# A change to a kernel

A Trainium2 kernel in Tile. Each change is traced through the code before it is run; then its result is given, and at the end why.

## The inputs

From the reference program:

~~~python
D_MODEL = 2048
BATCH = 1
SEQ = 256
DEPTH = 2
MOBA_WIDTH = D_MODEL // 2
MOBA_HEAD_DIM = 64
MOBA_HEADS = MOBA_WIDTH // MOBA_HEAD_DIM
MOBA_BLOCK = 256
MOBA_TOPK = 3
MOBA_Q_CHUNK = 16
ROPE_THETA = 500000.0
ROPE_DIM = MOBA_HEAD_DIM // 4
GMLP_WIDTH = D_MODEL - MOBA_WIDTH
GMLP_CHUNK = 128
GMLP_GROUP_DIM = 128
GMLP_GROUPS = GMLP_WIDTH // GMLP_GROUP_DIM
GMLP_LN_EPS = 1e-5
EVEN_IN_WIDTH = 3 * MOBA_WIDTH + 2 * GMLP_WIDTH
RWKV_HEAD_DIM = 64
RWKV_HEADS = D_MODEL // RWKV_HEAD_DIM
DECAY_LORA = 96
AAA_LORA = 96
MV_LORA = 64
GATE_LORA = 256
RWKV_GN_EPS = 64e-5
D_FF = ((8 * D_MODEL // 3 + 255) // 256) * 256
CONV_WIDTH = 3
NORM_EPS = 1e-6
N_EVEN = (DEPTH + 1) // 2
N_ODD = DEPTH // 2
N_VRES = max(N_ODD - 1, 0)
kernel_name = 'hybrid_moba_gmlp_rwkv7_convffn'
_first_inputs = setup_inputs
_narrow_inputs = setup_inputs
~~~

The reference program's inputs, by name, type and shape:

~~~text
x: float32 [1, 256, 2048]
mix_norm_g: float32 [2, 2048]
ffn_norm_g: float32 [2, 2048]
final_norm_g: float32 [2048]
even_w_in: float32 [1, 2048, 5120]
even_w_out: float32 [1, 2048, 2048]
sgu_ln_g: float32 [1, 1024]
sgu_ln_b: float32 [1, 1024]
sgu_w: float32 [1, 8, 128, 128]
sgu_b: float32 [1, 8, 128]
rwkv_mu: float32 [1, 6, 2048]
rwkv_w_rkv: float32 [1, 3, 2048, 2048]
rwkv_w_o: float32 [1, 2048, 2048]
rwkv_w0: float32 [1, 2048]
rwkv_w1: float32 [1, 2048, 96]
rwkv_w2: float32 [1, 96, 2048]
rwkv_a0: float32 [1, 2048]
rwkv_a1: float32 [1, 2048, 96]
rwkv_a2: float32 [1, 96, 2048]
rwkv_g1: float32 [1, 2048, 256]
rwkv_g2: float32 [1, 256, 2048]
rwkv_k_k: float32 [1, 2048]
rwkv_k_a: float32 [1, 2048]
rwkv_r_k: float32 [1, 2048]
rwkv_gn_g: float32 [1, 2048]
rwkv_gn_b: float32 [1, 2048]
rwkv_v0: float32 [0, 2048]
rwkv_v1: float32 [0, 2048, 64]
rwkv_v2: float32 [0, 64, 2048]
ffn_w_up: float32 [2, 2048, 11264]
ffn_conv_w: float32 [2, 3, 5632]
ffn_conv_b: float32 [2, 5632]
ffn_w_down: float32 [2, 5632, 2048]
~~~

## The kernel

This version passes the check below. Parts that the changes do not touch are left out, as marked.

~~~python
import math
from contextlib import ExitStack
import numpy as np
import concourse.bass as bass
import concourse.tile as tile
from concourse import bass_utils, bacc, mybir
from concourse._compat import with_exitstack
F32 = mybir.dt.float32
F32R = mybir.dt.float32r
AF = mybir.ActivationFunctionType
ALU = mybir.AluOpType
AX = mybir.AxisListType
PSUM = bass.MemoryType.PSUM
P = 128
D = 2048
S = 256
KT = D // P
DFF = 5632
FT = DFF // P
NEG = -1.0e30
VEC = {}
def _vec_layout():
    off = 0
    for name, n in (("mix0", 16), ("ffn0", 16), ("mix1", 16), ("ffn1", 16), ("fin", 16),
                    ("mu", 96), ("w0", 16), ("a0", 16), ("kk", 16), ("ka", 16), ("rk", 16),
                    ("gnb", 16), ("cw0", 132), ("cb0", 44), ("cw1", 132), ("cb1", 44)):
        VEC[name] = off
        off += n
    return off
NVEC = _vec_layout()
CST = {"ident": 0, "cos": 128, "sin": 384, "amask": 640, "tril": 1024}
NCST = 1024 + 128
LEVELS = (2, 4, 8, 16)
CSR = {"aq": 0, "m1": 256, "eye": 288, "lev": 320, "par": 384, "sel": 386, "rst": 388}
NCSR = 388 + 4 * 65
DEC = math.exp(-0.5) / 2
KO = 12
BANKS = {"pd": 2, "pa": 1, "sc": 3}
class Trunk:
    def __init__(self, ctx, tc, a):
        self.ctx, self.tc, self.nc, self.a = ctx, tc, tc.nc, a
        nc = self.nc
        self.const = ctx.enter_context(tc.tile_pool(name="const", bufs=1))
        self.xpool = ctx.enter_context(tc.tile_pool(name="xpool", bufs=1))
        self.wpool = ctx.enter_context(tc.tile_pool(name="wpool", bufs=1))
        self.spool = ctx.enter_context(tc.tile_pool(name="spool", bufs=1))
        self.ps = ctx.enter_context(tc.tile_pool(name="ps", bufs=1, space=PSUM))
        self.turn = 0
        self.x2 = [self.xpool.tile([P, 2, S], F32, name=f"x{k}") for k in range(KT // 2)]
        self.x = [self.x2[k // 2][:, k % 2] for k in range(KT)]
        self.vec = self.const.tile([P, NVEC], F32, name="vec")
        nc.sync.dma_start(self.vec[:, 0:16], a["vec"][:, 0:16])
        self.ident = self.const.tile([P, 128], F32, name="ident")
        self.mean_col = self.const.tile([P, 1], F32, name="mean_col")
        nc.gpsimd.memset(self.mean_col, 1.0 / D)
        warm = self.spool.tile([P, 1], F32, name="warm")
        nc.scalar.activation(warm, self.mean_col, AF.Gelu)
        self.mhalf = self.const.tile([P, 16], F32, name="mhalf")
        nc.gpsimd.memset(self.mhalf, -0.5)
    def bank(self, tag):
        return self.ps.tile([P, 512], F32, name=tag, bufs=BANKS[tag])
    def twin(self):
        return self.ps.tile([P, 2, 512], F32, name="pp")
    def dense_bank(self):
        self.turn += 1
        if self.turn % 4 < 2:
            return self.bank("pd")
        if self.turn % 4 == 2:
            self.two = self.twin()
        return self.two[:, self.turn % 2]
    def v(self, name, i=0, n=1):
        o = VEC[name] + i
        return self.vec[:, o:o + n]
    def load_w(self, src, n, np_=P):
        nc = self.nc
        raw = self.wpool.tile([P, 1024], F32, name="w_raw", bufs=4)
        if isinstance(src, list):
            n *= len(src)
            for i, s in enumerate(src):
                nc.sync.dma_start(raw[:np_, i * s.shape[-1]:(i + 1) * s.shape[-1]], s)
        else:
            nc.sync.dma_start(raw[:np_, :n], src)
        hi = self.wpool.tile([P, 1024], F32R, name="w_hi", bufs=3)
        lo = self.wpool.tile([P, 1024], F32R, name="w_lo", bufs=3)
        halves = [(slice(None, np_), slice(j, min(j + 512, n))) for j in range(0, n, 512)]
        for h in halves:
            nc.scalar.copy(hi[h], raw[h])
        for h in halves:
            nc.vector.tensor_sub(lo[h], raw[h], hi[h])
        return hi, lo
    def feed(self, blocks, pieces):
        nc = self.nc
        for src in blocks:
            n = src.shape[-1]
            raw = self.wpool.tile([P, 1024], F32, name="w_raw", bufs=4)
            nc.sync.dma_start(raw[:, :n], src)
            hi = self.wpool.tile([P, 1024], F32R, name="w_hi", bufs=3)
            lo = self.wpool.tile([P, 1024], F32R, name="w_lo", bufs=3)
            self.fed.append((hi, lo))
            for j in range(0, n, 512):
                e = min(j + 512, n)
                nc.scalar.copy(hi[:, j:e], raw[:, j:e])
                yield
            for j in range(0, n, pieces):
                nc.vector.tensor_sub(lo[:, j:j + pieces], raw[:, j:j + pieces], hi[:, j:j + pieces])
                yield
    def dense_f(self, xc, o, sub=2, n=None):
        nc = self.nc
        n = n or len(xc)
        for k in range(n):
            if k % 8 == 0:
                kn = min(8, n - k)
                self.fneed += (kn + 3) // 4
            if k % sub == 0:
                self.fneed += 1
                while self.fdone < self.fneed + AHEAD and next(self.feeder, self) is not self:
                    self.fdone += 1
                if k % 8 == 0:
                    hi, lo = self.fed.pop(0)
            j = k % 8 * P
            h, l = hi[:, j:j + P], lo[:, j:j + P]
            if k < n - 1:
                nc.tensor.matmul(o, h, xc[k], start=k == 0, stop=False)
            nc.tensor.matmul(o[:, 0:S], l, xc[k][:, 0:S], start=False, stop=False)
            if k == n - 1:
                nc.tensor.matmul(o, h, xc[k], start=False, stop=True)
            if (k + 1) % sub == 0:
                yield
    def dense_ag(self, src, xc, ps, mw=P, sub=None, n=None):
        nc = self.nc
        n = n or len(xc)
        w = mw * len(ps)
        step = 1024 // w
        load = lambda k0: self.load_w(src[:, k0 * w:min(k0 + step, n) * w], (min(k0 + step, n) - k0) * w)
        nxt = load(0)
        for k0 in range(0, n, step):
            kn = min(step, n - k0)
            hi, lo = nxt
            for k in range(k0, k0 + kn):
                if k == k0 + kn - 1 and k0 + kn < n:
                    nxt = load(k0 + kn)
                for i, o in enumerate(ps):
# ... lines 143 to 153 left out
                    if k == n - 1:
                        nc.tensor.matmul(o, h, xc[k], start=False, stop=True)
                if sub and (k + 1) % sub == 0:
                    yield
    def dense_a(self, src, xc, mw=P, ms=1, two=True):
        ps = [self.dense_bank()[:mw, 0:S * (1 + two)] for _ in range(ms)]
        for _ in self.dense_ag(src, xc, ps, mw):
            pass
        return ps
    def fold(self, out, o):
        t = self.spool.tile([P, S], F32, name="half", bufs=2)[:o.shape[0]]
        self.nc.scalar.copy(t, o[:, S:2 * S])
        self.nc.vector.tensor_add(out, o[:, 0:S], t)
    def accumulate(self, m, o):
        for h in range(0, o.shape[-1], S):
            self.nc.vector.tensor_add(self.x[m], o[:, h:h + S], self.x[m])
    def dense_bg(self, src, xc, ps, pre=lambda k: None, one=0):
        nc = self.nc
        n = KT
        def load(k0):
            pre(k0)
            cut = 1 if k0 < one else 2
            return [self.load_w(src[:, k * 512:(k + cut) * 512], 512 * cut) for k in range(k0, k0 + 2, cut)]
        nxt = load(0)
        for k0 in range(0, n, 2):
            cut = 1 if k0 < one else 2
            ws = nxt
            for k in (k0, k0 + 1):
                if k == k0 and k0 + 2 < n:
                    nxt = load(k0 + 2)
                j = (k - k0) % cut * 512
# ... lines 185 to 192 left out
    def dense_b(self, src, xc, pre=lambda k: None, one=0):
        ps = [self.dense_bank() for _ in range(2)]
        for _ in self.dense_bg(src, xc, ps, pre, one):
            pass
        return ps
    def norm_begin(self, g, pool, tag):
        self.ng = g
        self.nacc = None
        self.nxc = []
        self.npool, self.ntag = pool, tag
    def norm_square(self, k):
        nc = self.nc
        sq = self.spool.tile([P, S], F32, name="sq", bufs=2)
        nc.scalar.activation(sq, self.x[k], AF.Square)
        if k == KT - 1:
            self.nlast = sq
        elif k == 0:
            self.nacc = self.spool.tile([P, S], F32, name="sqacc")
            nc.gpsimd.tensor_scalar_add(self.nacc, sq, KT * 1e-6)
        else:
            nc.gpsimd.tensor_add(self.nacc, self.nacc, sq)
    def norm_gain(self, k):
        nc = self.nc
        x, g = self.x[k], self.v(self.ng, k)
        if self.ng == "fin":
            if k % 2 == 0:
                self.nxc.append(self.npool.tile([P, 2, S], F32, name=self.ntag))
            nc.scalar.activation(self.nxc[-1][:, k % 2], x, AF.Identity, scale=g)
        elif self.npool is not None:
            t = self.npool.tile([P, 2 * S], F32R, name=self.ntag)
# ... lines 223 to 226 left out
    def norm_feed(self, k):
        self.norm_square(k)
        self.norm_gain(k)
    def rsqrt_cols(self, out, src, eps):
        t = self.spool.tile([P, 16], F32, name="rs_tmp", bufs=2)
        n = out.shape[-1]
        self.nc.gpsimd.tensor_scalar_add(t[:, :n], src, eps)
        self.nc.gpsimd.tensor_tensor(out, t[:, :n], self.mhalf[:, :n], op=ALU.pow)
    def norm_end(self):
        nc = self.nc
# ... lines 237 to 241 left out
        self.rcol = self.spool.tile([P, 2], F32, name="rcol", bufs=2)
        ms = self.spool.tile([P, 2], F32, name="ms", bufs=2)
        nc.vector.tensor_copy(ms, ps[:, 0:2])
        nc.gpsimd.tensor_tensor(self.rcol, ms, self.mhalf[:, 0:2], op=ALU.pow)
        self.rb = self.spool.tile([P, S], F32, name="rb", bufs=1)
        pb = self.bank("pa")
# ... lines 248 to 253 left out
    def split(self, t, src):
        nc = self.nc
        hi, lo = t[:, 0:S], t[:, S:2 * S]
        if len(src.shape) == 3:
            hi, lo = (z.rearrange("p (c t) -> p c t", c=2) for z in (hi, lo))
        nc.scalar.copy(hi, src)
        nc.vector.tensor_sub(lo, src, hi)
    def residual(self, w, xc, ms=1):
        for m in range(0, KT, ms):
            for i, o in enumerate(self.dense_a(w[m // ms], xc, ms=ms, two=len(xc) >= KT and m < KT - 1)):
                self.accumulate(m + i, o)
                self.norm_feed(m + i)
    def first(self, k):
        self.nc.sync.dma_start(self.x2[k // 2], self.a["xT"][k // 2])
        for i in (k, k + 1):
            self.norm_gain(i)
    def even(self, xcp, ypool, ytag):
        nc, a = self.nc, self.a
        yc = [ypool.tile([P, 2 * S], F32R, name=ytag) for _ in range(KT)]
        with self.tc.tile_pool(name="even", bufs=1) as ev:
            self.norm_begin("mix0", xcp, "xc")
            xc = self.nxc
            ps0 = self.dense_b(a["w_evb"][0], xc, self.first, 2)
            for k in range(KT):
                self.norm_square(k)
            nc.sync.dma_start(self.ident, a["cst"][:, 0:128])
            lnb = ev.tile([P, 3, 1024], F32, name="lnb")
            c2 = ev.tile([P, NCST - 128], F32, name="cst2")
            wsT = ev.tile([P, 8, P], F32, name="wsT")
            cc = lambda n, w: c2[:, CST[n] - 128:CST[n] - 128 + w]
            def gains(b):
                cs = slice(512 * b, 512 * b + 512)
                nc.sync.dma_start(lnb[:, 0:2, cs], a["sgu_vec"][:, 0:2, cs].to_broadcast([P, 2, 512]))
            gains(0)
            def consts(k):
                if k == 6:
                    gains(1)
                elif k == 8:
                    nc.sync.dma_start(lnb[:, 2], a["sgu_vec"][:, 2].to_broadcast([P, 1024]))
                elif k == 10:
                    nc.sync.dma_start(wsT, a["sgu_wT"])
                elif k == 12:
                    nc.sync.dma_start(c2, a["cst"][:, 128:NCST])
                elif k == 14:
                    nc.sync.dma_start(self.vec[:, 16:NVEC], a["vec"][:, 16:NVEC])
            self.norm_end()
            vn = ev.tile([P, 2, 1024], F32, name="vn")
            for b in range(2):
                ps = ps0 if b == 0 else self.dense_b(a["w_evb"][b], xc, consts)
                for t in range(2):
                    gv = ev.tile([P, 4, P], F32, name="gv", bufs=2)
                    nc.scalar.activation(gv.rearrange("p a b -> p (a b)"), ps[t], AF.Gelu,
                                         scale=self.rcol[:, t:t + 1])
                    st = ev.tile([P, 4, 6], F32, name="st", bufs=2)
                    mv = ev.tile([P, 4, 2], F32, name="mv", bufs=2)
                    rs = ev.tile([P, 4], F32, name="rs", bufs=2)
# ... lines 310 to 320 left out
            wm = ev.tile([P, 8, P], F32, name="wm")
            nc.vector.tensor_mul(wm, wsT, cc("tril", P).unsqueeze(1).to_broadcast([P, 8, P]))
            for g in range(8):
                o, = self.dense_a(a["w_eva"][g], xc)
                u = ev.tile([P, S], F32, name="u", bufs=2)
                self.fold(u, o)
                nc.gpsimd.tensor_mul(u, u, self.rb)
                nc.scalar.activation(u, u, AF.Gelu)
                pm = self.bank("pa")
# ... lines 330 to 332 left out
                mx = ev.tile([P, 2, P], F32, name="mx", bufs=2)
                nc.vector.tensor_add(mx, pm[:, 0:S].rearrange("p (c t) -> p c t", c=2),
                                     lnb[:, 2, g * P:(g + 1) * P].unsqueeze(1).to_broadcast([P, 2, P]))
                nc.vector.tensor_mul(u, u, mx.rearrange("p c t -> p (c t)"))
                self.split(yc[8 + g], u)
            vt = ev.tile([P, 2, 1024], F32, name="vt")
            for b in range(2):
# ... lines 340 to 343 left out
            w = dict(vt=vt, xc=xc, cc=cc, qs=[ev.tile([P, S], F32, name=f"qs{i}") for i in range(2)])
            for n in ("cos", "sin"):
                w[n] = ev.tile([P, S], F32, name=n)
                nc.gpsimd.tensor_mul(w[n], cc(n, S), self.rb)
            for p in range(10):
                heads = self.heads_in(p, ev, w) if p < 8 else iter(())
                lead(heads, RL)
                weave((self.heads_values(p - 2, ev, w, yc), 3) if p >= 2 else (iter(()), 1),
                      (self.heads_scores(p - 1, ev, w), 4) if 1 <= p < 9 else (iter(()), 1),
                      (heads, 18 - RL))
        return yc[8:] + yc[:8]
    def heads_in(self, p, ev, w):
        nc = self.nc
        q = ev.tile([P, 2, S], F32, name="qk", bufs=3)
        for i in range(2):
            o = self.dense_bank()
            for k, _ in enumerate(self.dense_ag(self.a["w_eva"][8 + 2 * p + i], w["xc"], [o], sub=2)):
                if i and k == 4:
                    nc.vector.tensor_add(q[:, 0], q[:, 0], w["qs"][0])
                yield
            raw = ev.tile([P, S], F32, name="qraw", bufs=2)
            self.fold(raw, o)
            u = ev.tile([P, S], F32, name="qu", bufs=2)
# ... lines 367 to 373 left out
    def heads_scores(self, p, ev, w):
# ... lines 375 to 386 left out
        for h in range(2):
            e = ev.tile([P, 384], F32, name="e", bufs=4)
# ... lines 389 to 392 left out
        for e in es:
            mx = ev.tile([P, 4], F32, name="smx", bufs=4)
# ... lines 395 to 403 left out
    def heads_values(self, p, ev, w, yc):
# ... lines 405 to 408 left out
        for n, (e, mx) in zip(("pa", "sc"), zip(*w.pop(p))):
            rc = ev.tile([P, 2], F32, name="src", bufs=2)
# ... lines 411 to 416 left out
            pT = ev.tile([P, 384], F32, name="pT", bufs=2)
# ... lines 418 to 425 left out
        yield
        self.split(yc[p], po[:, 0:S])
    def ffn(self, l):
        nc, a = self.nc, self.a
        xc, hc = self.nxc, []
        with self.tc.tile_pool(name=f"ffn{l}", bufs=1) as fp:
            for j in range(FT):
# ... lines 433 to 435 left out
                gt = fp.tile([P, 2 + S], F32, name="gt", bufs=2)
                nc.gpsimd.memset(gt[:, 0:2], 0.0)
                self.fold(gt[:, 2:2 + S], og)
                nc.gpsimd.tensor_mul(gt[:, 2:2 + S], gt[:, 2:2 + S], self.rb)
                cv = fp.tile([P, S], F32, name="cv", bufs=2)
                nc.vector.tensor_scalar(cv, gt[:, 0:S], self.v(f"cw{l}", j), self.v(f"cb{l}", j),
# ... lines 442 to 446 left out
                sg = fp.tile([P, S], F32, name="sg", bufs=2)
                nc.scalar.activation(sg, cv, AF.Silu)
                up = fp.tile([P, S], F32, name="up", bufs=2)
                self.fold(up, ou)
                nc.gpsimd.tensor_mul(up, up, self.rb)
                nc.gpsimd.tensor_mul(up, up, sg)
                t = fp.tile([P, 2 * S], F32R, name="hc", bufs=FT)
                self.split(t, up)
# ... lines 455 to 458 left out
    def final(self, out):
        nc = self.nc
        for k, t in enumerate(self.nxc):
            for h in ((0, 1), (1, 2)) if k == 0 else ((0, 2),):
                e, rb = (nc.gpsimd, self.rb) if k % 3 == 2 else (nc.vector, self.pb)
                v = t[:, h[0]:h[1]]
                e.tensor_mul(v, v, rb.unsqueeze(1).to_broadcast([P, h[1] - h[0], S]))
                nc.sync.dma_start(out[k, :, h[0]:h[1]], v)
    def rwkv(self, xcp):
        nc, a, tc = self.nc, self.a, self.tc
        with ExitStack() as es:
            rp = es.enter_context(tc.tile_pool(name="rw", bufs=1))
            mp = es.enter_context(tc.tile_pool(name="rwm", bufs=16))
            cr = rp.tile([P, NCSR], F32, name="csr")
            nc.scalar.dma_start(cr, a["csr"])
            self.cc = lambda n, w, o=0: cr[:, CSR[n] + o:CSR[n] + o + w]
            hv = rp.tile([P, 4, 16], F32, name="hv")
# ... lines 476 to 480 left out
            vt = rp.tile([P, 2, D], F32, name="vt")
            tl = [rp.tile([P, 2 * S], F32R, name=f"tl{i}") for i in range(2)]
            sg = [rp.tile([P, 2 * S], F32R, name=f"sg{i}") for i in range(2)]
            with tc.tile_pool(name="rwh", bufs=1) as hp:
                hd, xv = [], []
                om = hp.tile([P, 16], F32, name="om")
                nc.vector.tensor_scalar(om, self.v("mu", 48, 16), -1.0, 1.0, op0=ALU.mult, op1=ALU.add)
                def spread(t, m):
                    nc.scalar.copy(t[:, 0:S], m)
                    nc.vector.tensor_sub(t[:, S:2 * S], m, t[:, 0:S])
                for k in range(KT):
                    t = hp.tile([P, 2 * S + 1], F32, name=f"hd{k}")
                    nc.gpsimd.memset(t[:, 0:1], 0.0)
                    hd.append(t)
                def first():
                    for k in range(KT):
# ... lines 497 to 499 left out
                        m = hp.tile([P, S], F32, name="mix", bufs=3)
# ... lines 501 to 503 left out
                        t = xcp.tile([P, 2 * S], F32R, name="xc")
# ... lines 505 to 507 left out
                def mix(i, k, pool, tag, bufs):
                    d = hd[k]
                    if i == 1:
                        nc.vector.tensor_sub(d[:, S + 1:2 * S + 1], d[:, 0:S], d[:, 1:S + 1])
                    m = pool.tile([P, S], F32, name=tag, bufs=bufs)
                    nc.vector.scalar_tensor_tensor(m, d[:, S + 1:2 * S + 1], self.v("mu", 16 * i + k),
                                                   d[:, 1:S + 1], op0=ALU.mult, op1=ALU.add)
                    return m
                def mixes(i, out, pool, tag):
                    for k in range(KT):
                        t = pool.tile([P, 2 * S], F32R, name=tag)
                        spread(t, mix(i, k, hp, "mix", 3))
                        out.append(t)
                        yield
                def value(b):
                    ps = [self.dense_bank() for _ in range(2)]
                    yield from self.dense_bg(a["w_v1"][b], xv, ps)
                    for t in range(2):
                        nc.scalar.copy(vt[:, t, b * 512:(b + 1) * 512], ps[t])
                    yield
                def lora(i, src, mw, ms, post):
# ... lines 529 to 534 left out
                    for k in range(KT):
                        if k % step == 0:
                            n = min(step, KT - k) * w
                            raw = self.wpool.tile([P, 1024], F32, name="w_raw", bufs=4)
                            nc.sync.dma_start(raw[:, :n], src[:, k * w:k * w + n])
                        for j in ms_:
                            c = k % step * w + j * mw
                            nc.tensor.matmul(ps[j], raw[:, c:c + mw], xc[k], start=k == 0, stop=k == KT - 1)
                        if k % 4 == 3:
                            for q in range(k + LA - 3, min(k + LA + 1, KT)):
                                xc.append(mix(i, q, hp, "mv", LA))
                                yield
                    post(ps)
                    yield
                def post_w(ps):
                    m = hp.tile([P, S], F32, name="mix", bufs=3)
                    nc.scalar.activation(m[:96], ps[0], AF.Tanh)
                    self.split(tl[0][:96], m[:96])
                def post_a(ps):
                    self.split(tl[1][:96], ps[0])
                def post_g(ps):
                    for i, o in enumerate(ps):
                        m = hp.tile([P, S], F32, name="mix", bufs=3)
                        nc.scalar.activation(m, o, AF.Tanh, scale=0.5)
                        nc.vector.tensor_scalar(m, m, 0.5, 0.5, op0=ALU.mult, op1=ALU.add)
                        self.split(sg[i], m)
# ... lines 561 to 565 left out
                f = first()
                lead(f, 4)
                v0 = value(0)
                for k in range(8):
                    lead(f, 2)
                    lead(v0, 1)
                    if k >= 4:
                        lead(lw, 1)
                weave((v0, 1), (value(1), 9), (lw, 17 - 4), (take(mk, 8), 8))
                weave((value(2), 9), (la, 17), (mk, 8))
                v3 = value(3)
                lead(v3, 1)
                weave((v3, 8), (lg, 17), (mr, MR))
            w = dict(xk=xk, xr=xr, vt=vt, tl=tl, sg=sg)
            with tc.tile_pool(name="rws", bufs=1) as sp:
                yc = []
                def part(n, end=KO):
                    for p in range(len(yc), min(len(yc) + n, end)):
                        t = mp.tile([P, 2 * S], F32R, name="mx")
                        self.split(t, vt[:, :, p * P:(p + 1) * P])
                        yc.append(t)
                def early(m0, m1):
                    for m in range(m0, m1):
                        o = self.bank("pd")
                        yield from self.dense_f(yc, o)
                        self.accumulate(m, o)
                blocks = [a[n][m][:, j:min(j + 1024, w_)] for n, m_, w_ in (("w_kr", 32, D), ("w_o1", KT, KO * P))
                          for m in range(m_) for j in range(0, w_, 1024)]
                self.fed, self.fneed, self.fdone = [], 0, 0
                self.feeder = self.feed(blocks, 2 * P)
                for j in range(9):
                    chain = self.quad(j - 1, sp, w) if j else iter(())
                    tail = self.quad_tail(j - 2, sp, w) if j > 1 else iter(())
                    if j == 8:
                        part(KO)
                        chain = chained(chain, self.quad_tail(7, sp, w))
                        drive(chain, tail, early(0, KT), KT * KO // 2)
                    else:
                        drive(chain, tail, self.quad_in(j, sp, w, part if j == 7 else None), 34)
            part(KT, KT)
            self.norm_begin("ffn1", xcp, "xc")
            self.residual(a["w_o1b"], yc[KO:], 2)
    def mm3(self, o, wh, wl, t, start, stop):
        xh, xl = t[:, 0:S], t[:, S:2 * S]
        k = wh.shape[0]
        self.nc.tensor.matmul(o, wh, xh[:k], start=start, stop=False)
        self.nc.tensor.matmul(o, wh, xl[:k], start=False, stop=False)
        self.nc.tensor.matmul(o, wl, xh[:k], start=False, stop=stop)
    def quad_in(self, j, sp, w, part):
        nc, a, cc, hv = self.nc, self.a, self.cc, self.hv
        tt, act = nc.vector.tensor_tensor, nc.scalar.activation
        c4 = lambda t: t.rearrange("p (c t) -> p c t", c=4)
        flat = lambda t: t.rearrange("p c t -> p (c t)")
        d = dict(E=sp.tile([P, 2, 4, 65], F32, name="E"), Ei=sp.tile([P, 2, 4, 65], F32, name="Ei"),
                 fs=sp.tile([P, 2, 3], F32, name="fs", bufs=2), kk=sp.tile([P, 2, S], F32, name="kkt"),
                 kp=sp.tile([P, 2, S], F32, name="kp"), ta=sp.tile([P, 2, S], F32, name="ta"),
                 n8=sp.tile([P, 2, 2, 4], F32, name="n8", bufs=2), n4=sp.tile([P, 2, 4], F32, name="n4", bufs=2),
                 ar=sp.tile([P, 2, 2, 4, 64], F32, name="ar", bufs=2))
        for z in range(2):
            p = 2 * j + z
            pk = self.bank("pd")
            dk = self.dense_f(w["xk"], pk)
            wh, wl = self.load_w(a["w_l2"][p, :, 0:2 * P], 2 * P)
            yield from take(dk, 3 if z == 0 else 1)
            pz = self.bank("pa")
            for i in range(2):
                self.mm3(pz[:, i * S:(i + 1) * S], wh[:96, i * P:(i + 1) * P], wl[:96, i * P:(i + 1) * P],
                         w["tl"][i], True, True)
            th = sp.tile([P, 4, 65], F32, name="th")
            nc.gpsimd.memset(th[:, :, 0:1], 0.0)
            act(th[:, :, 1:65], c4(pz[:, 0:S]), AF.Tanh, scale=0.5, bias=hv[:, 0, p:p + 1])
            ta = d["ta"][:, z]
            act(ta, pz[:, S:2 * S], AF.Tanh, scale=0.5, bias=hv[:, 1, p:p + 1])
            yield from take(dk, 1)
            nc.vector.tensor_scalar_add(th[:, :, 1:65], th[:, :, 1:65], 1.0)
            cs = sp.tile([P, 4, 65], F32, name="cs")
            nc.vector.tensor_tensor_scan(flat(cs), cc("rst", 260), flat(th), 0.0, op0=ALU.mult, op1=ALU.add)
            yield from take(dk, 1)
            tt(th, cs, cs[:, :, 32:33].to_broadcast([P, 4, 65]), op=ALU.subtract)
            E, Ei = d["E"][:, z], d["Ei"][:, z]
            act(flat(E), flat(th), AF.Exp, scale=-DEC)
            act(flat(Ei), flat(th), AF.Exp, scale=DEC)
            yield from take(dk, 1)
            tt(d["fs"][:, z], E[:, 0:3, 64], Ei[:, 1:4, 0], op=ALU.mult)
            kp = d["kp"][:, z]
            nc.vector.tensor_scalar(kp, ta, hv[:, 2, p:p + 1], hv[:, 3, p:p + 1], op0=ALU.mult, op1=ALU.add)
            nc.vector.tensor_scalar(ta, ta, 0.5, 0.5, op0=ALU.mult, op1=ALU.add)
            nc.gpsimd.tensor_mul(c4(ta), c4(ta), Ei[:, :, 1:65])
            yield from dk
            pr = self.bank("pd")
            dr = self.dense_f(w["xr"], pr)
            yield from take(dr, 1)
            kk = d["kk"][:, z]
            sq = sp.tile([P, S], F32, name="ksq")
            kr = sp.tile([P, S], F32, name="kr", bufs=2)
            self.fold(kr, pk)
            act(kk, kr, AF.Copy, scale=self.v("kk", p))
            act(sq, kr, AF.Square, scale=self.v("kk", p))
            nc.gpsimd.tensor_mul(kp, kr, kp)
            for _ in dr:
                if part and z:
                    part(2)
                yield
            ge = lambda t: t.rearrange("p (g e) t -> p g e t", e=2)
            rr = sp.tile([P, S], F32, name="kr", bufs=2)
            self.fold(rr, pr)
            tt(d["ar"][:, z, :, 0::3], ge(c4(rr)), ge(E)[:, :, :, 1:65], op=ALU.mult)
            nc.vector.scalar_tensor_tensor(rr, rr, self.v("rk", p), kp, op0=ALU.mult, op1=ALU.mult)
            if z == 0:
                w["sums"] = lambda: self.sums((sq, rr), d, 0)
# ... lines 676 to 679 left out
            if z == 0:
                w["sums"]()
    def sums(self, ts, d, z):
        nc = self.nc
        pb = self.bank("sc")
        for i, t in enumerate(ts):
            for c in range(2):
                nc.tensor.transpose(pb[:, i * S + c * P:i * S + (c + 1) * P], t[:, c * P:(c + 1) * P], self.ident)
        nc.vector.tensor_reduce(d["n8"][:, z].rearrange("p i n -> p (i n)"),
                                pb.rearrange("p (n t) -> p n t", t=64), axis=AX.X, op=ALU.add)
        n4 = d["n4"][:, z]
        nc.gpsimd.tensor_scalar_max(n4, d["n8"][:, z, 0], 1e-24)
        nc.gpsimd.tensor_tensor(n4, n4, self.mhalf[:, 0:4], op=ALU.pow)
    def quad(self, j, sp, w):
        nc, a, cc, vt = self.nc, self.a, self.cc, w["vt"]
        mm, tt = nc.tensor.matmul, nc.vector.tensor_tensor
        Q = range(2)
        hs = [slice(0, 64), slice(64, 128)]
        qs = [slice(32 * q, 32 * q + 32) for q in range(4)]
        c2 = lambda t: t.rearrange("p (c t) -> p c t", c=2)
        flat = lambda t: t.rearrange("p a t -> p (a t)")
        d = w[j]
        ar4 = [d["ar"][:, z].rearrange("p g (e a) t -> p (g e) (a t)", e=2) for z in Q]
        bk = sp.tile([P, 4, 256], F32, name="bk", tag="bkuv")
        pn = self.bank("sc")
        for z in Q:
            for c in range(2):
                for h in range(2):
                    mm(pn[hs[h], z * S + c * P:z * S + (c + 1) * P],
                       d["n4"][:, z, 2 * c + h:2 * c + h + 1].to_broadcast([P, 64]), self.ident,
                       start=True, stop=True)
        kp4 = d["kp"].rearrange("p z (c e t) -> p (z c) e t", c=2, e=2)
        Ei4 = d["Ei"].rearrange("p z (c e) t -> p (z c) e t", e=2)
        for e in range(2):
            nc.gpsimd.tensor_mul(bk[:, :, 192 * e:192 * e + 64], kp4[:, :, e], Ei4[:, :, e, 1:65])
        yield 1
        k2 = flat(d["kk"])
        tt(k2, k2, pn, op=ALU.mult)
        tt(bk[:, :, 64:192], d["ta"].rearrange("p z (c t) -> p (z c) t", c=2),
           d["kk"].rearrange("p z (c t) -> p (z c) t", c=2), op=ALU.mult)
        tt(d["ar"].rearrange("p z g a t -> p (z g) a t")[:, :, 1:3],
           d["kk"].rearrange("p z (g e t) -> p (z g) e t", g=2, e=2),
           d["E"].rearrange("p z (g e) t -> p (z g) e t", e=2)[:, :, :, 0:64], op=ALU.mult)
        yield 2
        AQ = sp.tile([P, 8, 2, P], F32, name="AQ")
        bk4 = [bk[:, 2 * z:2 * z + 2].rearrange("p c (e n) -> p (c e) n", e=2) for z in Q]
        for z in Q:
            if z:
                pp = self.twin()
            pqs = [pp[:, h] if z else self.bank("sc") for h in range(2)]
            for c in range(4):
                for h in range(2):
                    mm(pqs[h][:, c * P:(c + 1) * P], bk4[z][hs[h], c], ar4[z][hs[h], c], start=True, stop=True)
            for h in range(2):
                i = 4 * z + 2 * h
                tt(AQ[:, i:i + 2].rearrange("p i e t -> p i (e t)"), c2(pqs[h]),
                   cc("aq", 2 * P).unsqueeze(1).to_broadcast([P, 2, 2 * P]), op=ALU.mult)
        yield 2.5
        X = sp.tile([P, 8, 32], F32, name="X")
        Z = sp.tile([P, 8, 32], F32, name="Z")
        AT = lambda q, t: AQ[qs[q], :, 1 - q // 2, 32 * (t + q // 2 * 2):32 * (t + q // 2 * 2) + 32]
        for q in range(4):
            (nc.vector if q % 2 else nc.gpsimd).tensor_mul(
                Z[qs[q]], AT(q, q % 2), cc("m1", 32)[qs[q]].unsqueeze(1).to_broadcast([32, 8, 32]))
        tm = sp.tile([P, 2, 3, P], F32, name="tm")
        pts = [self.bank("sc") for _ in Q]
        for z in Q:
            for c in range(3):
                nc.tensor.transpose(pts[z][:, c * P:(c + 1) * P], bk4[z][:, c], self.ident)
            nc.scalar.copy(flat(tm[:, z]), pts[z][:, 0:384])
        tt(Z, Z, cc("eye", 32).unsqueeze(1).to_broadcast([P, 8, 32]), op=ALU.add)
        nc.vector.transpose(flat(X), flat(Z))
        yield 2.5
        for li, b in enumerate(LEVELS):
            fh = lambda t: t.rearrange("p (n two b) -> p n two b", two=2, b=b)[:, :, 0, :]
            pp = self.twin()
            py, pu = pp[:, 0], pp[:, 1]
            for i in range(8):
                for q in range(4):
                    mm(py[qs[q], i * 16:(i + 1) * 16], AT(q, q % 2)[:, i], fh(X[qs[q], i]), start=True, stop=True)
            Y = sp.tile([P, 8, 16], F32, name="Y")
            tt(Y, py[:, 0:128].rearrange("p (i n) -> p i n", i=8),
               cc("lev", 16, 16 * li).unsqueeze(1).to_broadcast([P, 8, 16]), op=ALU.mult)
            yield 1
            for i in range(8):
                for q in range(4):
                    mm(pu[qs[q], i * 16:(i + 1) * 16], Z[qs[q], i], Y[qs[q], i], start=True, stop=True)
            xf = X.rearrange("p i (n two b) -> p (i n) two b", two=2, b=b)[:, :, 0, :]
            tt(xf, pu[:, 0:128].rearrange("p (m b) -> p m b", b=b), xf, op=ALU.add)
            nc.vector.transpose(flat(Z), flat(X))
            yield 1.3
        Z6 = sp.tile([P, 8, 2, 32], F32, name="Z6")
        for i in range(2):
            nc.gpsimd.tensor_mul(Z6[:, :, i], Z, cc("par", 1, i).unsqueeze(2).to_broadcast([P, 8, 32]))
        pp = self.twin()
        py, pu = pp[:, 0], pp[:, 1]
        for i in range(8):
            for q in (0, 2):
                mm(py[qs[q + 1], i * 32:(i + 1) * 32], AT(q, 1)[:, i], X[qs[q], i], start=True, stop=True)
        Y3 = sp.tile([P, 8, 32], F32, name="Y3", tag="Yg")
        nc.vector.tensor_scalar_mul(flat(Y3)[qs[1]], py[qs[1], 0:S], -1.0)
        nc.scalar.mul(flat(Y3)[qs[3]], py[qs[3], 0:S], -1.0)
        vq = vt[:, :, 2 * j * P:2 * (j + 1) * P]
        UV = sp.tile([P, 2, 4, P], F32, name="UV", tag="bkuv")
        for e in range(2):
            nc.gpsimd.tensor_copy(UV[hs[e], :, e::2], vq[hs[e]].rearrange("p c (z n) -> p z c n", z=2))
        yield 1
        for i in range(8):
            for q in (0, 2):
                mm(pu[qs[q], i * 32:(i + 1) * 32], Y3[qs[q + 1], i], Z[qs[q + 1], i], start=True, stop=True)
        nc.vector.tensor_copy(Z6[qs[0], :, 1], pu[qs[0], 0:S].rearrange("p (i n) -> p i n", i=8))
        nc.scalar.copy(Z6[qs[2], :, 1], pu[qs[2], 0:S].rearrange("p (i n) -> p i n", i=8))
        Z = Z6.rearrange("p i two n -> p i (two n)")
        gng = sp.tile([P, 2, P], F32, name="gng", tag="Yg")
        nc.sync.dma_start(gng.rearrange("p z n -> p (z n)"),
                          a["gn_g"][:, 2 * j * P:2 * (j + 1) * P].to_broadcast([P, S]))
        on = sp.tile([P, 2, 4, 64], F32, name="on")
        bv = sp.tile([P, 2, 4, 64], F32, name="bv")
        on2 = on.rearrange("p z (c h) n -> p z c (h n)", c=2)
        s6 = sp.tile([P, 2, 4, 6], F32, name="s6")
        mv = sp.tile([P, 8, 2], F32, name="mv4")
        d.update(gng=gng, on=on, on2=on2, bv=bv, mv=mv)
        yield 1
        fss = sp.tile([P, 3, 4], F32, name="fss")
        for h in range(2):
            nc.gpsimd.tensor_mul(fss[:, :, h::2].rearrange("p c z -> p z c"), d["fs"],
                                 cc("sel", 1, h).unsqueeze(2).to_broadcast([P, 2, 3]))
        po = self.twin()
        for c in range(4):
# ... lines 809 to 816 left out
            for z in Q:
                for h in range(2):
                    mm(pc[hu, z, h * 64:h * 64 + 64], AQ[hv, 4 * z + 2 * h + g, e, 64 * (1 - e):64 * (2 - e)],
                       uh(z, h)[hv], start=c == 0, stop=c == 0 or h == 1)
            R = sp.tile([P, 2, P], F32, name="R", tag="Rg")
            nc.scalar.copy(R[hu], pc[hu])
            if c == 1:
                for z in Q:
                    nc.gpsimd.tensor_mul(bv[:, z].rearrange("p (c h) n -> p c h n", c=2),
                                         vq[:, :, z * P:(z + 1) * P].rearrange("p c (h n) -> p c h n", h=2),
                                         d["n8"][:, z, 1].rearrange("p (c h) -> p c h", c=2).unsqueeze(3)
# ... lines 828 to 842 left out
            for z in Q:
                for h in range(2):
                    mm(pc[hv, z, h * 64:h * 64 + 64], AQ[:, 4 * z + 2 * h + g, e, 64 * e:64 * e + 64], uh(z, h),
                       start=c == 0, stop=c == 0 or h == 1)
            if c < 3:
                sn = pU[:, :, P:P + 64]
                if c:
                    sn = sp.tile([P, 2, 64], F32, name="sr")
                    tt(sn, sr, pU[:, :, P:P + 64], op=ALU.add)
                st = sp.tile([P, 4, 64], F32, name="st")
                tt(st.rearrange("p (z h) n -> p z h n", z=2), sn.unsqueeze(2).to_broadcast([P, 2, 2, 64]),
                   fss[:, c].rearrange("p (z h) -> p z h", z=2).unsqueeze(3).to_broadcast([P, 2, 2, 64]), op=ALU.mult)
                if c < 2:
                    sr = sp.tile([P, 2, 64], F32, name="srs")
# ... lines 857 to 861 left out
    def moments(self, d, s6, g):
        for z in range(2):
            for h in range(2):
                i = 2 * g + h
                self.nc.vector.bn_stats(s6[:, z, i], d["on"][:, z, i])
                self.nc.vector.bn_aggr(d["mv"][:, 4 * z + i], s6[:, z, i])
    def quad_tail(self, j, sp, w):
        nc, a, vt, d = self.nc, self.a, w["vt"], w.pop(j)
        c2 = lambda t: t.rearrange("p (c t) -> p c t", c=2)
        on, on2, bv, mv, gng = (d[n] for n in ("on", "on2", "bv", "mv", "gng"))
        on8 = on.rearrange("p z i n -> p (z i) n")
        rs = sp.tile([P, 8], F32, name="rs4")
        self.rsqrt_cols(rs, mv[:, :, 1], 64e-5)
        mb = sp.tile([P, 8], F32, name="mb")
        nc.gpsimd.tensor_scalar_mul(mb, mv[:, :, 0], -1.0)
        nc.gpsimd.tensor_mul(mb, mb, rs)
        yield 1
        yield 1
        for i in range(8):
            nc.scalar.activation(on8[:, i], on8[:, i], AF.Identity, scale=rs[:, i:i + 1], bias=mb[:, i:i + 1])
            if i % 4 == 3:
                z = i // 4
                nc.gpsimd.tensor_mul(on2[:, z], on2[:, z], gng[:, z].unsqueeze(1).to_broadcast([P, 2, P]))
                nc.gpsimd.tensor_add(on[:, z], on[:, z], bv[:, z])
                yield 1
        yield 1
        wh2, wl2 = self.load_w([a["w_l2"][2 * j + z, :, 2 * P:4 * P] for z in range(2)], 2 * P)
        yield 1
        for z in range(2):
            p = 2 * j + z
            wh, wl = (t[:, 2 * z * P:2 * (z + 1) * P] for t in (wh2, wl2))
            pg = self.bank("sc")
            for i in range(2):
                self.mm3(pg[:, 0:S], wh[:, i * P:(i + 1) * P], wl[:, i * P:(i + 1) * P], w["sg"][i], i == 0, i == 1)
            g = sp.tile([P, S], F32, name="g", tag="Rg")
            nc.scalar.copy(g, pg[:, 0:S])
            for c in range(2):
                nc.tensor.transpose(pg[:, S + c * P:S + (c + 1) * P], on2[:, z, c], self.ident)
            nc.vector.scalar_tensor_tensor(vt[:, :, p * P:(p + 1) * P], c2(pg[:, S:2 * S]), self.v("gnb", p), c2(g),
                                           op0=ALU.add, op1=ALU.mult)
            yield 1
CW = 32.2
AHEAD = 5
RL = 5
LA, MR = 8, 14
def take(g, n):
    for _ in range(n):
        if next(g, g) is g:
            return
        yield
def lead(g, n):
    for _ in take(g, n):
        pass
def weave(*gens):
    live = [[g, n, 0] for g, n in gens]
    while live:
        e = min(live, key=lambda t: (t[2] + 0.5) / t[1])
        e[2] += 1
        if next(e[0], live) is live:
            live.remove(e)
def chained(*gens):
    for g in gens:
        yield from g
def drive(chain, side, fill, units):
    done = 0.0
    for wt in chain:
        next(side, None)
        done += wt * units / CW
        while done >= 1:
            next(fill, None)
            done -= 1
    for _ in chained(side, fill):
        pass
@with_exitstack
def tile_trunk(ctx: ExitStack, tc: tile.TileContext, a: dict, out):
    t = Trunk(ctx, tc, a)
    nc = t.nc
    with tc.tile_pool(name="xc", bufs=16) as xcp:
        t.xcp = xcp
        with tc.tile_pool(name="ye", bufs=16) as yp:
            yc = t.even(xcp, yp, "ye")
            t.norm_begin("ffn0", xcp, "xc")
            t.residual(a["w_out0"], yc)
        t.ffn(0)
        t.rwkv(xcp)
        t.ffn(1)
        t.final(out)
def _pack_a(w):
    k, m = w.shape
    return np.ascontiguousarray(
        w.reshape(k // P, P, m // P, P).transpose(2, 1, 0, 3).reshape(m // P, P, k))
def _pack_b(w):
    k, m = w.shape
    return np.ascontiguousarray(
        w.reshape(k // P, P, m // 512, 512).transpose(2, 1, 0, 3).reshape(m // 512, P, (k // P) * 512))
def _col(v):
    return np.asarray(v).reshape(-1, P).T
# ... lines 959 to 999 left out
def layout(x, mix_norm_g, ffn_norm_g, final_norm_g, even_w_in, even_w_out, sgu_ln_g, sgu_ln_b, sgu_w,
# ... lines 1001 to 1004 left out
    a = {}
    a["xT"] = np.ascontiguousarray(n(x)[0].T.reshape(KT // 2, 2, P, S).transpose(0, 2, 1, 3))
    mg, fg, mu = n(mix_norm_g), n(ffn_norm_g), n(rwkv_mu)[0]
    cw, cb = n(ffn_conv_w), n(ffn_conv_b)
# ... lines 1009 to 1018 left out
    perm = (np.arange(16)[:, None] * 64 + d).reshape(-1)
    qp, kp = _pack_a(q[:, perm]), _pack_a(k[:, perm])
    a["w_eva"] = np.concatenate([_pack_a(u), np.stack([qp, kp], 1).reshape(16, P, D)])
    a["w_evb"] = np.concatenate([_pack_b(vg), _pack_b(v)])
    wo = n(even_w_out)[0]
# ... lines 1024 to 1036 left out
    wo = n(rwkv_w_o)[0]
    a["w_o1"] = _pack_a(wo[:KO * P])
    a["w_o1b"] = np.ascontiguousarray(
        wo[KO * P:].reshape(KT - KO, P, 8, 256).transpose(2, 1, 0, 3).reshape(8, P, -1))
    nar = lambda t: np.ascontiguousarray(
        n(t)[0].reshape(KT, P, -1).transpose(1, 0, 2).reshape(P, -1))
    a["w_l1w"], a["w_l1a"] = nar(rwkv_w1), nar(rwkv_a1)
    a["w_l1g"] = nar(rwkv_g1)
# ... lines 1045 to 1051 left out
_RESULT = "out_0_dram"
def kernel(**inputs):
    arrays = layout(**inputs)
    nc = bacc.Bacc("TRN2", target_bir_lowering=False, num_devices=1)
    aps = {k: nc.dram_tensor(k, v.shape, F32, kind="ExternalInput").ap() for k, v in arrays.items()}
    out = nc.dram_tensor(_RESULT, (KT // 2, P, 2, S), F32, kind="ExternalOutput").ap()
    with tile.TileContext(nc) as tc:
        tile_trunk(tc, aps, out)
    r = bass_utils.run_bass_kernel_spmd(nc, [arrays], core_ids=[0])
    y = np.asarray(r.results[0][_RESULT])
    return np.ascontiguousarray(y.transpose(0, 2, 1, 3).reshape(D, S).T)[None]
~~~

## The check

Each version is built for the chip and then run in the instruction-level simulator with its race detector on. The run must end, and the outputs must be finite and agree with the reference within bounds. A version can fail by a data race, a semaphore race, a deadlock, NaN or inf, wrong values, a read of memory that it has not written, or a refusal by the build. The simulator fills memory that was never written with NaN and refuses most reads of bytes that still belong to an earlier tile. Tile gives a tile its slot at its first write; tiles of one tag take their slots in the order in which the code first writes them, while other ready work may be reordered; a deadlock over slots is found when the kernel is built.

## Change 1, to the kernel above

~~~diff
--- before.py
+++ after.py
@@ -113,7 +113,7 @@
                 self.fneed += (kn + 3) // 4
             if k % sub == 0:
                 self.fneed += 1
-                while self.fdone < self.fneed + AHEAD and next(self.feeder, self) is not self:
+                while self.fdone < self.fneed + self.ahead and next(self.feeder, self) is not self:
                     self.fdone += 1
                 if k % 8 == 0:
                     hi, lo = self.fed.pop(0)
@@ -591,18 +591,22 @@
                         self.accumulate(m, o)
                 blocks = [a[n][m][:, j:min(j + 1024, w_)] for n, m_, w_ in (("w_kr", 32, D), ("w_o1", KT, KO * P))
                           for m in range(m_) for j in range(0, w_, 1024)]
-                self.fed, self.fneed, self.fdone = [], 0, 0
+                self.fed, self.fneed, self.fdone, self.ahead = [], 0, 0, AHEAD
                 self.feeder = self.feed(blocks, 2 * P)
+                def lastly():
+                    for _ in range(KO, KT):
+                        part(1, KT)
+                        yield 1
                 for j in range(9):
                     chain = self.quad(j - 1, sp, w) if j else iter(())
                     tail = self.quad_tail(j - 2, sp, w) if j > 1 else iter(())
                     if j == 8:
                         part(KO)
-                        chain = chained(chain, self.quad_tail(7, sp, w))
-                        drive(chain, tail, early(0, KT), KT * KO // 2)
+                        self.ahead = 3
+                        chain = chained(chain, self.quad_tail(7, sp, w), lastly())
+                        drive(chain, tail, early(0, KT), KT * KO // 2, 14)
                     else:
                         drive(chain, tail, self.quad_in(j, sp, w, part if j == 7 else None), 34)
-            part(KT, KT)
             self.norm_begin("ffn1", xcp, "xc")
             self.residual(a["w_o1b"], yc[KO:], 2)
     def mm3(self, o, wh, wl, t, start, stop):
@@ -701,6 +705,11 @@
         d = w[j]
         ar4 = [d["ar"][:, z].rearrange("p g (e a) t -> p (g e) (a t)", e=2) for z in Q]
         bk = sp.tile([P, 4, 256], F32, name="bk", tag="bkuv")
+        kp4 = d["kp"].rearrange("p z (c e t) -> p (z c) e t", c=2, e=2)
+        Ei4 = d["Ei"].rearrange("p z (c e) t -> p (z c) e t", e=2)
+        for e in range(2):
+            nc.gpsimd.tensor_mul(bk[:, :, 192 * e:192 * e + 64], kp4[:, :, e], Ei4[:, :, e, 1:65])
+        yield 3
         pn = self.bank("sc")
         for z in Q:
             for c in range(2):
@@ -708,11 +717,6 @@
                     mm(pn[hs[h], z * S + c * P:z * S + (c + 1) * P],
                        d["n4"][:, z, 2 * c + h:2 * c + h + 1].to_broadcast([P, 64]), self.ident,
                        start=True, stop=True)
-        kp4 = d["kp"].rearrange("p z (c e t) -> p (z c) e t", c=2, e=2)
-        Ei4 = d["Ei"].rearrange("p z (c e) t -> p (z c) e t", e=2)
-        for e in range(2):
-            nc.gpsimd.tensor_mul(bk[:, :, 192 * e:192 * e + 64], kp4[:, :, e], Ei4[:, :, e, 1:65])
-        yield 1
         k2 = flat(d["kk"])
         tt(k2, k2, pn, op=ALU.mult)
         tt(bk[:, :, 64:192], d["ta"].rearrange("p z (c t) -> p (z c) t", c=2),
@@ -720,7 +724,7 @@
         tt(d["ar"].rearrange("p z g a t -> p (z g) a t")[:, :, 1:3],
            d["kk"].rearrange("p z (g e t) -> p (z g) e t", g=2, e=2),
            d["E"].rearrange("p z (g e) t -> p (z g) e t", e=2)[:, :, :, 0:64], op=ALU.mult)
-        yield 2
+        yield 2.5
         AQ = sp.tile([P, 8, 2, P], F32, name="AQ")
         bk4 = [bk[:, 2 * z:2 * z + 2].rearrange("p c (e n) -> p (c e) n", e=2) for z in Q]
         for z in Q:
@@ -734,7 +738,7 @@
                 i = 4 * z + 2 * h
                 tt(AQ[:, i:i + 2].rearrange("p i e t -> p i (e t)"), c2(pqs[h]),
                    cc("aq", 2 * P).unsqueeze(1).to_broadcast([P, 2, 2 * P]), op=ALU.mult)
-        yield 2.5
+        yield 3.5
         X = sp.tile([P, 8, 32], F32, name="X")
         Z = sp.tile([P, 8, 32], F32, name="Z")
         AT = lambda q, t: AQ[qs[q], :, 1 - q // 2, 32 * (t + q // 2 * 2):32 * (t + q // 2 * 2) + 32]
@@ -749,7 +753,7 @@
             nc.scalar.copy(flat(tm[:, z]), pts[z][:, 0:384])
         tt(Z, Z, cc("eye", 32).unsqueeze(1).to_broadcast([P, 8, 32]), op=ALU.add)
         nc.vector.transpose(flat(X), flat(Z))
-        yield 2.5
+        yield 3.5
         for li, b in enumerate(LEVELS):
             fh = lambda t: t.rearrange("p (n two b) -> p n two b", two=2, b=b)[:, :, 0, :]
             pp = self.twin()
@@ -760,14 +764,14 @@
             Y = sp.tile([P, 8, 16], F32, name="Y")
             tt(Y, py[:, 0:128].rearrange("p (i n) -> p i n", i=8),
                cc("lev", 16, 16 * li).unsqueeze(1).to_broadcast([P, 8, 16]), op=ALU.mult)
-            yield 1
+            yield 0.85
             for i in range(8):
                 for q in range(4):
                     mm(pu[qs[q], i * 16:(i + 1) * 16], Z[qs[q], i], Y[qs[q], i], start=True, stop=True)
             xf = X.rearrange("p i (n two b) -> p (i n) two b", two=2, b=b)[:, :, 0, :]
             tt(xf, pu[:, 0:128].rearrange("p (m b) -> p m b", b=b), xf, op=ALU.add)
             nc.vector.transpose(flat(Z), flat(X))
-            yield 1.3
+            yield 1.05
         Z6 = sp.tile([P, 8, 2, 32], F32, name="Z6")
         for i in range(2):
             nc.gpsimd.tensor_mul(Z6[:, :, i], Z, cc("par", 1, i).unsqueeze(2).to_broadcast([P, 8, 32]))
@@ -886,7 +890,6 @@
                 yield 1
         yield 1
         wh2, wl2 = self.load_w([a["w_l2"][2 * j + z, :, 2 * P:4 * P] for z in range(2)], 2 * P)
-        yield 1
         for z in range(2):
             p = 2 * j + z
             wh, wl = (t[:, 2 * z * P:2 * (z + 1) * P] for t in (wh2, wl2))
@@ -899,8 +902,9 @@
                 nc.tensor.transpose(pg[:, S + c * P:S + (c + 1) * P], on2[:, z, c], self.ident)
             nc.vector.scalar_tensor_tensor(vt[:, :, p * P:(p + 1) * P], c2(pg[:, S:2 * S]), self.v("gnb", p), c2(g),
                                            op0=ALU.add, op1=ALU.mult)
-            yield 1
-CW = 32.2
+            if z or j < 7:
+                yield 1
+CW = 34.5
 AHEAD = 5
 RL = 5
 LA, MR = 8, 14
@@ -922,11 +926,11 @@
 def chained(*gens):
     for g in gens:
         yield from g
-def drive(chain, side, fill, units):
+def drive(chain, side, fill, units, more=0):
     done = 0.0
     for wt in chain:
         next(side, None)
-        done += wt * units / CW
+        done += wt * units / (CW + more)
         while done >= 1:
             next(fill, None)
             done -= 1
~~~

### Trace

1. The hunks in the diff's order.
   - `dense_f`: the look-ahead constant becomes `self.ahead`.
   - `rwkv`: `self.ahead` is set to AHEAD, then to 3 at j == 8. A new generator `lastly` calls `part(1, KT)` four times and joins the chain. `drive` gets `more` = 14. The later `part(KT, KT)` is removed. This touches list `yc`, tag "mx" (16 slots) and `vt`.
   - `quad`: the two gpsimd writes into `bk` move above the `pn` matmuls, with `yield 3` between. The later weights change.
   - `quad_tail`: the yield after `load_w` goes, and the final yield becomes `if z or j < 7`.
   - CW becomes 34.5, and `drive` divides by `CW + more`.

2. `self.ahead`: is it set before its first read? It is assigned on the line above `self.feeder`, and `dense_f` runs only under the later `drive` calls. That closes it.

3. Does ahead = 3 starve `dense_f`? A 1024-column block takes 2 copies and 4 subs, so 6 feeder steps. `fneed` grows by 2 at k = 0 and by 1 per pair, also 6. A 512-column block gives 3 and 3. At k = 0, `fneed` is 3, exactly two copies and the first sub, covering k = 0 and 1. Any non-negative look-ahead is therefore enough. As to slots, "w_hi" has 3. At the end of a 1024 block, 3 steps ahead complete the next 512 block and do not begin another, so current, next and the `load_w` of `quad_tail` make 3. No excess is seen.

4. Moved `bk`: who writes its sources? `d["kp"]` and `d["Ei"]` come from the `quad_in` of the preceding round, which `drive` drains before the next quad starts. Next, `kk`, `E` and `ta` are single-slot tiles that the next `quad_in` rewrites, and quad now reads them after `yield 3`. That yield advances the fill by floor(3 · 34 / 34.5) = 2 steps. `quad_in` spends its first three steps in `take(dk, 3)`; it writes `ta` on the fourth and `E` and `kk` later. The reads are issued first, so the slot order holds. Parts of `quad_in` are left out, but these writes are printed.

5. The number of yields at the head of quad is unchanged (one dropped, one added). The side tail for j − 2 therefore reaches `gng` and `g` well before the new `Y3` (tag "Yg") and `R` (tag "Rg"): its 7 steps fit in the 12 yields ahead of `Y3`. That closes.

6. `lastly`: are the sources ready? Tail 6 writes `vt` for p = 12, 13 and tail 7 for p = 14, 15. `lastly` follows tail 7 in the chain, and Tile's dependency tracking orders the reads of `vt` after those writes. Each `part(1, KT)` appends one tile, giving 16 "mx" tiles in 16 slots. So `yc[KO:]` has four entries for `residual`. That part is sound.

7. Who else uses `yc` while `lastly` appends to it? `early` does `yield from self.dense_f(yc, o)` with no `n`. Inside, `n = n or len(xc)` runs when each row's generator is first advanced, and `xc` is the live list. Before the change the list grew past 12 only after `drive` had drained `early`, so n was always 12. Now the question is whether all 16 rows have started before the first append.

8. Counting steps. With n = 12 each row yields 6 times, so row m starts at fill step 6m + 1: row 13 at 79, row 14 at 85, row 15 at 91. One chain unit is worth 96 / 48.5 = 1.979 steps.
   - Quad's printed weights: 3 + 2.5 + 3.5 + 3.5 + 4 · 1.9 + 1 + 1 = 22.1.
   - The yields in the c loop are left out. In the old version the printed weights were 1 + 2 + 2.5 + 2.5 + 9.2 + 1 + 1 = 19.2 against CW = 32.2, which suggests 13.0 for the loop; the new quad is then about 35.1, near 34.5.
   - Tail 7 yields 1 + 1 + 2 + 1 + 1 = 6.
   
   Before the first append the chain has thus given about 41.1 units, or floor(81.3) = 81 steps: row 13 has started, rows 14 and 15 have not. After the first `lastly` yield, 42.1 units give 83 steps; after the second, 43.1 units give 85. Row 14 starts there with len(yc) = 14. The chain ends at about 45.1 units, 89 steps, so row 15 starts in the drain with len(yc) = 16. To start row 15 before the first append would need 46 units from quad and tail 7, a hidden loop of about 17.9 rather than 13.

9. What row 14 does with n = 14. The `w_o1` blocks are cut from KO · P = 1536 columns: `[0:1024]` and `[1024:1536]`. At k = 8 the second block is popped. Its feeder code loads `raw[:, :512]` and writes `hi[:, 0:512]` and `lo[:, 0:512]`. At k = 12, j = 12 % 8 · 128 = 512, so the matmuls read `hi[:, 512:640]` and `lo[:, 512:640]`. No instruction wrote those columns of that tile; the slot's upper half was last filled by an earlier 1024-column block in the 3-slot rotation. At k = 13 the range is 640:768. Row 15 with n = 16 would read up to column 1024. Does an extra pop fail first? 14 and 16 still give two pops per row, so no Python error intervenes.

10. Were the bytes readable, rows 14 and 15 would also add stale products for k ≥ 12, and the real contribution would be added again by `residual`: finite but wrong values. That is a later consequence of the same fault. The feeder being exhausted only returns `self` and ends the loop.

11. Weighing. The slot, order and look-ahead changes close. The live list read by `len(xc)` while `lastly` appends does not: under the inferred chain total it is certain on every schedule, since it is decided in the code's own order. The only reservation is the unseen loop weights, which would have to be far larger than CW suggests. The forecast is a read of weight columns that the tile never had written, still holding an earlier tile's data.

Verdict before the run: it reads memory that it has not written, or goes out of bounds (chance of passing: 8 in 100).

### Result

The version read memory that it had not written, or went out of bounds.

~~~text
RuntimeError: Attempt to read data for sbuf tensor w_hi_20191 (id: 2862) accessed memory that's potentially conflicting with
  - w_hi_20082 (line 97, id: 2845)
~~~

## Trying a fix

Step 9 found this fault: w_hi_20191 is the half-filled second block of a late row, and w_hi_20082, made by `feed` at line 97, is the earlier tile beneath its unwritten columns. The call in `early` has to fix n at KO; the `xk` and `xr` calls use full-length lists.

~~~diff
--- before.py
+++ after.py
@@ -588,5 +588,5 @@
                     for m in range(m0, m1):
                         o = self.bank("pd")
-                        yield from self.dense_f(yc, o)
+                        yield from self.dense_f(yc, o, n=KO)
                         self.accumulate(m, o)
                 blocks = [a[n][m][:, j:min(j + 1024, w_)] for n, m_, w_ in (("w_kr", 32, D), ("w_o1", KT, KO * P))
~~~

With n fixed at 12, every row reads 1536 columns, exactly what `w_o1` supplies, and closes its accumulation at k = 11; `residual` alone then adds the last four chunks. The appends touch no index below 12. The patch adds no tile. What remains is a fault hidden by the stop: a later read of the `w_hi` tiles, or left-out lines. Both looked sound in the trace, so a pass is likely. Chance of passing: 90 in 100.

The patched version passed the check.

The pass confirms the cause, since nothing else was changed; the patched version was not run on a chip. Passing `n=KO` cures the fault and gives up no overlap or part of the change. Collecting the last four tiles in a separate list would also serve. The forecast's "Both looked sound in the trace" is too wide: the trace did not check the left-out lines.

## Why change 1 failed

The deciding rule is that the simulator refuses most reads of a tile where it was not written, these matmul reads included; it comes from the check's text and the message. Before the change, `part(KT, KT)` ran only after `drive` had drained `early`, so `len(xc)` was 12 at each row's start. A chip would be harmed: by the code, products with stale weight columns would enter `self.x` (not run).

The trace in hindsight. The forecast was right; steps 7 to 9 decided it.

Step 8 rests on left-out loop weights: 32.2 − 19.2 = 13.0, but the new CW gives 34.5 − 22.1 = 12.4. With 12.4, 80 fill steps precede the first append and row 14 starts with 15 entries, not 14. Either way rows 14 and 15 start too late, so the finding stands.

Step 10 is false in "the real contribution would be added again by `residual`": the early products use stale columns, so `residual` adds the real contribution once.

Step 3's slot count holds for n = 12, the length that the patched version fixes. The two runs settle the reservation in step 11 about the unseen weights: some row did start after an append, since fixing n alone removed the failure.

To carry over. When a change moves appends to a list into a generator interleaved with its consumers, check whether a consumer takes `len` of that live list at its start, and compare that length with the columns its weight blocks hold.
